# A change to a kernel

A Trainium2 kernel in raw Bass. Each change is traced through the code before it is run; then its result is given, and at the end why.

## The inputs

From the reference program:

~~~python
D_MODEL = 1024
BATCH = 1
SEQ = 256
DEPTH = 2
CTX_LEN = 256
GRID_W = 64
NORM_EPS = 1e-6
N_BRANCHES = 3
GLA_HEADS = 4
GLA_DK = D_MODEL // (2 * GLA_HEADS)
GLA_DV = D_MODEL // GLA_HEADS
GLA_QK = GLA_HEADS * GLA_DK
GLA_V = GLA_HEADS * GLA_DV
GLA_RANK = 16
GLA_TEMP = 16.0
GLA_CHUNK = 64
HEAD_DIM = 128
ATT_Q_HEADS = D_MODEL // HEAD_DIM
ATT_KV_HEADS = ATT_Q_HEADS // 4
ATT_GROUP = ATT_Q_HEADS // ATT_KV_HEADS
ATT_Q = ATT_Q_HEADS * HEAD_DIM
ATT_KV = ATT_KV_HEADS * HEAD_DIM
ROPE_THETA = 10000.0
Q_BLOCK = 128
LRU_WIDTH = D_MODEL
LRU_BLOCKS = 8
LRU_BW = LRU_WIDTH // LRU_BLOCKS
LRU_C = 8.0
LRU_CONV = 4
LRU_CONV_LEFT = 2
D_FF = 2816
FFN_CONV = 3
FFN_CONV_LEFT = 1
IN_SPLITS = (GLA_QK, GLA_QK, GLA_V, GLA_V, GLA_RANK, GLA_RANK,
             ATT_Q, ATT_KV, ATT_KV, LRU_WIDTH, LRU_WIDTH, N_BRANCHES * D_MODEL)
D_IN = 2 * GLA_QK + 2 * GLA_V + 2 * GLA_RANK + ATT_Q + 2 * ATT_KV + 2 * LRU_WIDTH + N_BRANCHES * D_MODEL
~~~

The reference program's inputs, by name, type and shape:

~~~text
x: float32 [1, 256, 1024]
c: float32 [1, 1024]
ctx: float32 [1, 256, 1024]
c_ctx: float32 [1024]
w_ada: float32 [2, 1024, 6144]
b_ada: float32 [2, 6144]
norm_gains: float32 [2, 4, 1024]
w_in: float32 [2, 1024, 9760]
gla_w_decay: float32 [2, 2, 16, 512]
gla_b_decay: float32 [2, 2, 512]
gla_norm_g: float32 [2, 1024]
att_q_norm_g: float32 [2, 128]
att_k_norm_g: float32 [2, 128]
lru_conv_w: float32 [2, 4, 1024]
lru_conv_b: float32 [2, 1024]
lru_w_gates: float32 [2, 2, 2, 8, 128, 128]
lru_b_gates: float32 [2, 2, 2, 1024]
lru_lambda: float32 [2, 2, 1024]
w_branch: float32 [2, 3, 1024, 1024]
w_out: float32 [2, 1024, 1024]
ffn_w_up: float32 [2, 1024, 5632]
ffn_conv_w: float32 [2, 3, 5632]
ffn_conv_b: float32 [2, 5632]
ffn_w_down: float32 [2, 2816, 1024]
~~~

## The kernel

This version passes the check below. Parts that the changes do not touch are left out, as marked.

~~~python
from contextlib import ExitStack
import numpy as np
import concourse.bass as bass
from concourse import mybir
F32 = mybir.dt.float32
F32R = mybir.dt.float32r
I32 = mybir.dt.int32
ALU = mybir.AluOpType
ACT = mybir.ActivationFunctionType
AX_X = mybir.AxisListType.X
P = 128
D_MODEL, SEQ, CTX, DEPTH, GRID_W = 1024, 256, 256, 2, 64
TOK = CTX + SEQ
KT = D_MODEL // P
EPS = 1e-6
HEADS, DK, DV, RANK, TEMP, CHUNK = 4, 128, 256, 16, 16.0, 64
# ... lines 17 to 21 left out
UK, UC = 4, 256
RAW, HI, LEAD = 7, 3, 2
# ... lines 24 to 34 left out
LRP = 32
AK, AC = 2, 512
ADA_SUM = KT // AK
ADA_CHUNKS = DEPTH * 6 * D_MODEL // AC
# ... lines 39 to 48 left out
UNIT, PAIR_UNIT, LAST_UNIT, PAIR_AT = [], {}, {}, {}
# ... lines 50 to 59 left out
for _u, (_, _, _, _, _q) in enumerate(UNIT):
    PAIR_UNIT.setdefault(_q, _u)
    LAST_UNIT[_q] = _u
NQ = len(PAIR_UNIT)
# ... lines 64 to 70 stand in the diff
    mix = [lru + 2 * a + h for a in (1, 3, 5, 7) for h in range(2)] + list(range(y + 2, first_unit(0, "out", 3)))
    ffn = sorted([up + a for a in range(5, 2 * FT, 2)] + [up + a for a in (10, 18, 26, 34)]) + [down + a for a in range(1, 21)]
    return mix, ffn
ADA_MIX, ADA_FFN = ada_edges()
ADA_AT = {u: j for j, u in enumerate(ADA_MIX + ADA_FFN)}
# ... lines 76 to 85 left out
class Chain:
    def __init__(self, eng, sem):
        self.eng, self.sem, self.k = eng, sem, 0
    def link(self, ins):
        ins.then_inc(self.sem, 1)
        self.k += 1
        self.eng.wait_ge(self.sem, self.k)
def build(nc, xt, cvec, crow, weights, w_ada, w_ada_rows, w_gate, w_lr, w_dec, params, rope, out):
    with ExitStack() as ctx:
        def sb(name, shape, dt=F32):
            return ctx.enter_context(nc.sbuf_tensor(name, shape, dt))
        def sem(name):
            return ctx.enter_context(nc.semaphore(name))
# ... lines 99 to 105 left out
        msum = sb("msum", [P, 4, 2])
        mod = sb("mod", [P, DEPTH, 6 * KT, 2])
# ... lines 108 to 122 left out
        def at(name, slot, shape, dt=F32, extra=0):
            size = 4 * int(np.prod(shape[1:]))
            assert slot * SLOT + extra + size <= slots * SLOT, (name, slot, size, slots)
            return nc.alloc_sbuf_tensor_at(name, shape, dt, offset=base + slot * SLOT + extra)
        def tiles(name, slot, n, dt=F32):
            return at(name, slot, [P, n, TOK], dt)
        X, H, WR, WH, M = 0, 8, 24, 24 + 2 * RAW, 24 + 2 * RAW + 2 * HI
        x = tiles("x", X, KT)
        hh, hl = tiles("hh", H, KT, F32R), tiles("hl", H + KT, KT, F32R)
        y2, sq = tiles("y2", H, KT), tiles("sq", H + KT, KT)
        wraw = [at(f"wraw{i}", WR + 2 * i, [P, UK, UC]) for i in range(RAW)]
        wlo = [at(f"wlo{i}", WR + 2 * i, [P, UK, UC], F32R) for i in range(RAW)]
# ... lines 135 to 150 stand in the diff
        av = at("av", M + 16, [P, TOK // P, AKV * HD])
        ak = tiles("ak", M + 18, AKV)
        aq = tiles("aq", M + 20, AQ)
        state = at("state", M + 25, [P, 2, NCH, DV])
        gl_ke, gl_c, gl_ki, gl_ep, gl_qd = (tiles(n, M + 33 + 2 * i, 2)
                                            for i, n in enumerate(("gl_ke", "gl_c", "gl_ki", "gl_ep", "gl_qd")))
# ... lines 157 to 163 stand in the diff
        bh, bl = tiles("bh", M + 20, KT, F32R), tiles("bl", M + 28, KT, F32R)
        xc = tiles("xc", M + 36, BLOCKS)
        asq = [tiles(f"asq{i}", M + 44 + i, 1) for i in range(2)]
        arot = [at(f"arot{i}", s_, [P, 2, SEQ]) for i, s_ in enumerate((M + 46, M + 49))]
        astat = [tiles(f"astat{i}", M + 47 + i, 1) for i in range(2)]
        mixed = tiles("mixed", M + 8, KT)
        ev = tiles("ev", M + 16, 2)
        l_tr = tiles("l_tr", M + 18, 2)
        l_ti, l_a, l_th = (tiles(n, M + 44 + 2 * i, 2) for i, n in enumerate(("l_ti", "l_a", "l_th")))
# ... lines 173 to 182 left out
        fs = [tiles(f"fs{i}", M + 2 * FT + 4 + i, 1) for i in range(2)]
        ps = ctx.enter_context(nc.psum_tensor("ps", [P, 8, 512], F32))
# ... lines 185 to 187 left out
        MOD = [mod[:, l] for l in range(DEPTH)]
        s_in = [sem(f"x_loaded{j}") for j in range(4)]
        s_cin, s_par, s_rope = sem("cond_loaded"), sem("params_loaded"), sem("rope_loaded")
        s_const, s_ready = sem("pool_consts_made"), sem("vector_consts_made")
# ... lines 192 to 198 stand in the diff
        s_csil, s_c32 = sem("cond_silu_made"), sem("padded_cond_made")
        s_crow, s_cond, s_adat = sem("cond_rows_loaded"), sem("cond_rows_silu_made"), sem("ada_tiles_done")
# ... lines 201 to 204 left out
        s_ym, s_gain = sem("branch_scaled"), sem("gains_made")
        s_nt, s_hhi, s_hf, s_h = sem("scaled_made"), sem("h_hi_made"), sem("h_full_made"), sem("h_made")
# ... lines 207 to 213 stand in the diff
        s_keT, s_keTc, s_att, s_attm = sem("keT_done"), sem("keT_copied"), sem("gla_att_done"), sem("gla_att_masked")
        s_kv, s_state, s_o = sem("kv_done"), sem("states_made"), sem("gla_o_done")
# ... lines 216 to 230 left out
        s_c_gain, s_S0 = sem("first_gains_made"), sem("first_sum_copied")
        block = ctx.enter_context(nc.Block())
        def pcol(l, name):
            a, b = PCOLS[name]
            return par[:, l, a:b]
# ... lines 236 to 247 left out
        def wait_pair_taken(eng, l, name, i):
            q = PAIR_AT[l, name, i]
            eng.wait_ge(taken[q % 2], q // 2 + 1)
        def wait_pair_used(eng, q):
            eng.wait_ge(s_used, LAST_UNIT[q] + 1)
# ... lines 253 to 259 left out
        def att_items(l):
            ng = len(segs_of(c0_of(l)))
# ... lines 262 to 279 stand in the diff
                    sp_.wait_ge(s_used if prev == "w" else s_adat, pv + 1)
                if kind == "w":
                    sp_.dma_start(wraw[s][:], weights[v]).then_inc(raw_full[s], 16)
                else:
                    sp_.dma_start(wada[s][:], w_ada_rows[v]).then_inc(raw_full[s], 16)
            for k in range(0, KT, 2):
                sp_.wait_ge(s_x, KT * (2 * DEPTH - 1) + k + 2)
                sp_.dma_start(out[:, k:k + 2], x[:, k:k + 2, CTX:TOK]).then_inc(s_out, 16)
            sp_.wait_ge(s_out, 16 * KT // 2)
        def wait_raw(eng, n):
            eng.wait_ge(raw_full[n % RAW], 16 * (n // RAW + 1))
        @block.gpsimd
        def _(pool):
            pool.dma_start(cin[:], cvec).then_inc(s_cin, 16)
            pool.dma_start(par[:], params).then_inc(s_par, 16)
            pool.dma_start(cs[:], rope).then_inc(s_rope, 16)
# ... lines 296 to 310 left out
            for d, sign in enumerate((1, -1)):
# ... lines 312 to 314 left out
                    select(v, ALU.is_ge, 0.0, (c + 1) * CHUNK - 1, [[0, CHUNK]], -1)
                    select(v, ALU.is_ge, 0.0, sign * c * CHUNK, [[sign, CHUNK]], -sign)
# ... lines 317 to 343 stand in the diff
                    b = BLOCKS * l + n
# ... lines 345 to 351 left out
        def _(act):
            chain = Chain(act, s_c_act)
            link = chain.link
            A_ = nc.scalar.activation
            def hi(u):
                wait_raw(act, RING_W[u])
                if u >= HI:
                    act.wait_ge(s_used, u - HI + 1)
                A_(whi[u % HI][:], wraw[RING_W[u] % RAW][:], ACT.Copy).then_inc(s_hi, 1)
# ... lines 361 to 381 left out
            def evac_first(q):
# ... lines 383 to 387 left out
                if name == "gqk":
                    A_(gqk[:, i, 0, c0:], pair_[:, 0, c0:], ACT.Copy)
                    A_(gqk[:, i, 1, :], pair_[:, 1, :], ACT.Copy).then_inc(done, 1)
# ... lines 391 to 393 left out
                elif name == "akv" and i == 0:
                    A_(ak[:], pair_, ACT.Copy).then_inc(done, 1)
                elif name == "akv":
                    A_(av[:], pair_.rearrange("p a (b c) -> p (a b) c", c=256), ACT.Copy).then_inc(done, 1)
                elif name == "aq":
                    A_(aq[:, 2 * i:2 * i + 2, c0:], pair_[:, :, c0:], ACT.Copy).then_inc(done, 1)
# ... lines 400 to 414 left out
                elif name in ("out", "down"):
                    m = 2 * l + (name == "down")
                    squares, scaled_squares, _ = sums_of[name][min(i, 1)]
                    act.wait_ge(s_gain, 4 * l + (1 if name == "out" else 3) + 1)
# ... lines 419 to 435 left out
            def evac_second(q):
                l, name, i, _, _ = UNIT[PAIR_UNIT[q]]
                c0, two = c0_of(l), slice(2 * i, 2 * i + 2)
                if name == "y":
                    act.wait_ge(s_prod, prod_count(l, "y", i))
                    A_(bh[:, two, c0:], xc[:, two, c0:], ACT.Copy).then_inc(s_evh, 1)
                elif name == "b2":
                    act.wait_ge(s_mix, mix_count(l, "b2", i))
                    A_(mh[:, two, c0:], mixed[:, two, c0:], ACT.Copy, scale=0.5).then_inc(s_evh, 1)
                elif name == "up":
# ... lines 446 to 449 left out
                    A_(fh[:, i, c0:], fa[j][:, 1, c0:], ACT.Copy).then_inc(s_evh, 1)
            def edge(u):
                q = UNIT[u - 1][4] if u and LAST_UNIT[UNIT[u - 1][4]] == u - 1 else -1
                if q >= 0:
                    evac_first(q)
                if u + LEAD < NU and u + LEAD not in LATE:
                    hi(u + LEAD)
                if q >= 0:
                    evac_second(q)
            def root(dst, src, done):
                link(A_(dst, src, ACT.Ln, scale=1.0 / D_MODEL, bias=eps[:]))
                A_(dst, dst, ACT.Exp, scale=-0.5).then_inc(done, 1)
# ... lines 462 to 468 stand in the diff
                            c = slice(s * CTX, (s + 1) * CTX)
# ... lines 470 to 477 stand in the diff
                squares, scaled_squares, _ = sums_of[name][2]
# ... lines 479 to 484 left out
                if not last:
                    act.wait_ge(s_yt, 4 * m + 4)
                    A_(scaled_squares[:, 0, c0:], branches[:, 0], ACT.Square).then_inc(s_tsq, 1)
                    hi(LATE[m])
# ... lines 489 to 495 left out
                root(root1[name][:, c0:], ps[:, 6, c0:], s_r1)
# ... lines 497 to 504 stand in the diff
            A_(csil[:], cin[:], ACT.Silu).then_inc(s_csil, 1)
            act.preload_act_table_set(LN_EXP)
            for l in range(DEPTH):
                c0, segs = c0_of(l), segs_of(c0_of(l))
                def softplus():
                    link(A_(sp[:, 0], pcol(l, "lam"), ACT.Abs))
                    link(A_(sp[:, 0], sp[:, 0], ACT.Exp, scale=-1.0))
                    link(A_(sp[:, 0], sp[:, 0], ACT.Ln, bias=one[:]))
                    A_(sp[:, 1], pcol(l, "lam"), ACT.Relu, scale=-1.0).then_inc(s_sp, 1)
                if l == 0:
# ... lines 515 to 519 left out
                    A_(ssum[:], ps[:, 6], ACT.Copy).then_inc(s_S0, 1)
# ... lines 521 to 527 left out
                u0 = first_unit(l, "gqk")
# ... lines 529 to 543 left out
                def keT_copy(h):
                    act.wait_ge(s_keT, h + HEADS * l + 1)
                    A_(keT[:].rearrange("p d t k -> p d (t k)"), ps[:, 6:8], ACT.Copy).then_inc(s_keTc, 1)
                t_first = c0 // P
                def out_squares(h):
                    act.wait_ge(s_o, h + HEADS * l + 1)
                    for t in range(t_first, TOK // P):
                        ins = A_(go[:, t], ps[:, 4 + t // 2, DV * (t % 2):DV * (t % 2 + 1)], ACT.Square,
                                 accum_out=gstat[:, 0, t:t + 1])
                    link(ins)
# ... lines 554 to 562 stand in the diff
                edge(u0 + 5)
                for h in range(HEADS):
                    u = u0 + 6 + 4 * h
# ... lines 566 to 598 left out
                def probT_copy(k):
                    g, b = items[k][1], k % 2
                    act.wait_ge(s_pt, n0 + k + 1)
                    A_(probT[b][:, 0:2 * g + 2], ps[:, 6:8].rearrange("p a (b c) -> p (a b) c", c=SEQ)[:, 0:2 * g + 2],
                       ACT.Copy).then_inc(s_ptc, 1)
                def out_hi(k):
                    h, g = items[k]
                    act.wait_ge(s_av, n0 + k + 1)
                    A_(bh[:, h, g * CTX:(g + 1) * CTX], ps[:, 6, 0:SEQ], ACT.Copy).then_inc(s_ahi, 1)
# ... lines 608 to 666 left out
                def r_hi(i):
                    wait_pair_taken(act, l, "r", i)
                    act.wait_ge(s_used, first_unit(l, "b1", 3) + i // 2 + 1)
                    A_(bh[:, 2 * i:2 * i + 2, c0:], gqk[:, i, :, c0:], ACT.Copy).then_inc(s_evh, 1)
# ... lines 671 to 701 left out
        def _(dve):
            chain = Chain(dve, s_c_dve)
            link = chain.link
            V = nc.vector
            def lo(u):
                dve.wait_ge(s_hi, u + 1)
                s = RING_W[u] % RAW
                V.tensor_tensor(wlo[s][:], wraw[s][:], whi[u % HI][:].bitcast(F32), ALU.subtract).then_inc(s_lo, 1)
# ... lines 710 to 722 stand in the diff
                if j == 0:
# ... lines 724 to 728 left out
                for s, dst in enumerate((products[:], w[:]) if inside else (PAIR_OUT[0], PAIR_OUT[1])):
                    ins = V.scalar_tensor_tensor(dst, w[:], 1.0, cond[:, s], ALU.mult, ALU.mult,
                                                 accum_out=mod[:, layer, t, s:s + 1])
                ins.then_inc(s_adat, 1)
                if t % 4 == 3:
                    dve.wait_ge(s_adat, j + 1)
                    four = mod[:, layer, t - 3:t + 1, :]
                    V.tensor_tensor(four, four, pcol(layer, "b_ada")[:, t - 3:t + 1, None].broadcast_to([P, 4, 2]), ALU.add)\
                        .then_inc(s_ada, 1)
            def gains(l, n, k0=0, k1=KT):
                m, plus = ((1, 1.0), (2, 0.0), (4, 1.0), (5, 0.0))[n]
                return V.scalar_tensor_tensor(gmod[:, l, n, k0:k1], MOD[l][:, 8 * m + k0:8 * m + k1], plus,
                                              pcol(l, "gains")[:, 8 * n + k0:8 * n + k1, None].broadcast_to([P, k1 - k0, 2]),
                                              ALU.add, ALU.mult)
# ... lines 743 to 749 left out
            def evac_first(q):
# ... lines 751 to 768 left out
                elif name in ("b0", "b1", "b2"):
# ... lines 770 to 772 left out
                    V.scalar_tensor_tensor(dst, ev[:, :, c0:], 1.0, pair_[:, :, c0:], ALU.add, ALU.mult).then_inc(done, 1)
                    if name != "b1":
                        wait_pair_taken(dve, l, name, i)
                        V.tensor_tensor(mixed[:, two, c0:], mixed[:, two, c0:], ev[:, :, c0:], ALU.add).then_inc(s_mix, 1)
# ... lines 777 to 817 left out
            def evac_second(q):
                l, name, i, _, _ = UNIT[PAIR_UNIT[q]]
                c0, two = c0_of(l), slice(2 * i, 2 * i + 2)
                if name == "y":
                    dve.wait_ge(s_evh, split_count(l, name, i))
                    V.tensor_tensor(bl[:, two, c0:], xc[:, two, c0:], bh[:, two, c0:].bitcast(F32), ALU.subtract).then_inc(s_b, 1)
                elif name == "b2":
                    dve.wait_ge(s_evh, split_count(l, "b2", i))
                    V.scalar_tensor_tensor(ml[:, two, c0:], mixed[:, two, c0:], 0.5, mh[:, two, c0:].bitcast(F32),
                                           ALU.mult, ALU.subtract).then_inc(s_b, 1)
# ... lines 828 to 834 left out
            def edge(u):
                q = UNIT[u - 1][4] if u and LAST_UNIT[UNIT[u - 1][4]] == u - 1 else -1
                if q >= 0:
                    evac_first(q)
                if u + LEAD < NU and u + LEAD not in LATE:
                    lo(u + LEAD)
                if u in ADA_AT:
                    ada_tile(ADA_AT[u])
                if q >= 0:
                    evac_second(q)
# ... lines 845 to 849 left out
            def low_tile(n, k, src, c0):
                dve.wait_ge(s_hf, KT * n + k + 1)
                V.tensor_tensor(hl[:, k, c0:], src[:, k, c0:], hh[:, k, c0:].bitcast(F32), ALU.subtract).then_inc(s_h, 1)
            def branch_tile(m, k, src, name, c0):
                V.tensor_tensor(src[:, k, c0:], src[:, k, c0:], root1[name][:, c0:], ALU.mult).then_inc(s_ym, 1)
            def residual_tile(m, k, src, c0):
                dve.wait_ge(s_ym, KT * m + k + 1)
                V.tensor_tensor(x[:, k, c0:], x[:, k, c0:], src[:, k, c0:], ALU.add).then_inc(s_x, 1)
            def boundary(l, name):
                m, c0, q = 2 * l + (name == "down"), c0_of(l), PAIR_AT[l, name, 3]
                u0 = LAST_UNIT[q] + 1
# ... lines 861 to 866 left out
                if m == 2 * DEPTH - 1:
                    add_first_tile(0, s_tsq, 2 * m + 1).then_inc(s_tadd, 1)
                    dve.wait_ge(s_r1, m + 1)
                    for k in range(0, KT, 2):
# ... lines 871 to 876 left out
                        V.tensor_tensor(x[:, k:k + 2, c0:], x[:, k:k + 2, c0:], two, ALU.add).then_inc(s_x, 2)
# ... lines 878 to 895 left out
                V.tensor_tensor(ssum[:, c0:], w, ssum[:, c0:], ALU.add).then_inc(s_S, 1)
# ... lines 897 to 908 left out
            V.memset(csil32[:], 0.0).then_inc(s_ready, 1)
# ... lines 910 to 914 left out
            V.tensor_copy(csil32[:, :, 0:2], csil[:]).then_inc(s_c32, 1)
            for j in range(4):
                dve.wait_ge(s_sq, j + 1)
                if j:
                    ins = V.tensor_tensor(sq[:, 0:2], sq[:, 0:2], sq[:, 2 * j:2 * j + 2], ALU.add)
                    link(ins) if j < 3 else ins.then_inc(s_xs, 1)
            dve.wait_ge(s_par, 16)
            for l in range(DEPTH):
                c0, segs = c0_of(l), segs_of(c0_of(l))
                W = TOK - c0
                u0 = first_unit(l, "gqk")
                def softplus():
                    link(V.tensor_scalar(hbias[:], pcol(l, "b_gate"), 0.5, None, ALU.mult))
                    dve.wait_ge(s_sp, l + 1)
                    link(V.tensor_tensor(sp[:, 0], sp[:, 0], sp[:, 1], ALU.add))
# ... lines 930 to 933 left out
                else:
                    def scaled(k):
# ... lines 936 to 970 stand in the diff
                def decay_min(h):
                    n = h + HEADS * l
                    dve.wait_ge(s_ga, n + 1)
                    for d in range(2):
                        ins = V.tensor_scalar(gl_c[:, d], ps[:, 4 + d], pcol(l, "b_dec")[:, h * 2 + d:h * 2 + d + 1], 0.0,
                                              ALU.add, ALU.min)
# ... lines 977 to 1006 left out
                def mask_att(h):
# ... lines 1008 to 1019 left out
                    V.tensor_tensor(atts[:, 0, c0:], attm[:, 0, c0:], attm[:, 1, c0:], ALU.add).then_inc(s_attm, 1)
# ... lines 1021 to 1044 left out
                def norm_out(h):
                    dve.wait_ge(s_oT, h + HEADS * l + 1)
                    for v in range(2):
                        ins = V.tensor_scalar(gqk[:, h, v, c0:], ps[:, 6 + v, c0:],
                                              pcol(l, "g_gla")[:, h * 2 + v:h * 2 + v + 1], None, ALU.mult)
# ... lines 1050 to 1058 stand in the diff
                decayed_k(0)
                edge(u0 + 5)
                decayed_q(0)
                for h in range(HEADS):
                    u = u0 + 6 + 4 * h
# ... lines 1064 to 1090 left out
                def tile_rope(t, bank):
# ... lines 1092 to 1097 left out
                    V.tensor_tensor(v, arot[n % 2][:, 0], arot[n % 2][:, 1], ALU.add).then_inc(s_arope, 1)
# ... lines 1099 to 1112 left out
                def out_lo(k):
# ... lines 1114 to 1116 left out
                    V.tensor_tensor(bl[:, h, c], ps[:, 6, 0:SEQ], bh[:, h, c].bitcast(F32), ALU.subtract).then_inc(s_alo, 1)
# ... lines 1118 to 1159 left out
                def lru_h(n):
# ... lines 1161 to 1169 left out
                    V.tensor_tensor(xc[:, n, c0:], l_h[:, 0, c0:], l_h[:, 1, c0:], ALU.add).then_inc(s_lh, 1)
# ... lines 1171 to 1189 left out
                    if a - 2 in LRU_AT:
                        lru_h(LRU_AT.index(a - 2))
# ... lines 1192 to 1210 stand in the diff
        @block.tensor
        def _(pe):
# ... lines 1213 to 1226 stand in the diff
                if name in ("b0", "b1", "b2"):
                    return bh, bl
                return {"out": (mh, ml), "down": (fh, fl)}.get(name, (hh, hl))
            def ready(l, name, i, h):
# ... lines 1231 to 1241 left out
                elif name == "down":
                    pe.wait_ge(s_b, split_count(l, "up", min(UK * (h + 1), FT) - 1))
            def part(u, k):
# ... lines 1245 to 1267 left out
                else:
                    r = k // 2 if k < 4 else k - 4
                    x_ = x_lo if k in (1, 3) else x_hi
# ... lines 1271 to 1279 left out
            def parts(u, a, b):
                for k in range(a, b):
                    part(u + k // 6, k % 6)
            def tile_part(u, kk, n, steps):
                l, name, i, h, q = UNIT[u]
                c0, dst, s, k = c0_of(l), PAIR[q % 2], RING_W[u] % RAW, UK * h + kk
                if kk == 0 and 0 in steps:
                    if h == 0 and q >= 2:
                        pe.wait_ge(taken[q % 2], q // 2)
                    pe.wait_ge(s_hi, u + 1)
                if 0 in steps:
                    pe.wait_ge(s_hhi, KT * n + k + 1)
                for part in steps:
                    w, x_ = ((whi[u % HI], hh), (whi[u % HI], hl), (wlo[s], hh))[part]
                    if part == 1:
                        pe.wait_ge(s_h, KT * n + k + 1)
                    if part == 2 and kk == 0:
                        pe.wait_ge(s_lo, u + 1)
                    for r in range(2):
                        c = 0 if name == "gqk" and r == 1 else c0
                        ins = mm(dst[:, r, c:], w[:, kk, r * P:(r + 1) * P], x_[:, k, c:], start=k == 0 and part == 0,
                                 stop=k == KT - 1 and part == 2)
# ... lines 1302 to 1326 stand in the diff
                pe.wait_ge(s_tadd, 2 * m + (1 if m == 2 * DEPTH - 1 else 2))
                mm(ps[:, bank, c0:], ones[:], sums_of[name][0][j][:, 0, c0:], start=True, stop=False)
            def last_sum(l, name, bank, j):
# ... lines 1330 to 1332 left out
                mm(ps[:, bank, c0:], ones[:], sums_of[name][2][j][:, 1, c0:], start=False, stop=True).then_inc(done, 1)
# ... lines 1334 to 1349 left out
            for l in range(DEPTH):
                c0, segs = c0_of(l), segs_of(c0_of(l))
                if l == 0:
# ... lines 1353 to 1355 left out
                    for k in range(2):
                        ins = mm(ps[:, 6], ones[:], sq[:, k], start=k == 0, stop=k == 1)
                    ins.then_inc(s_stat, 1)
                    ada_pick(0)
                    first_rounds(1)
                    ada_pick(1)
                t_first = c0 // P
                u0 = first_unit(l, "gqk")
# ... lines 1364 to 1371 stand in the diff
                    pe.wait_ge(s_go, n * 2 + 1)
# ... lines 1373 to 1375 left out
                    for d in range(2):
                        for t in range(TOK // P):
# ... lines 1378 to 1425 left out
                def out_transposes(h):
# ... lines 1427 to 1429 left out
                    for v in range(2):
                        for t in range(t_first, TOK // P):
# ... lines 1432 to 1449 stand in the diff
                    if h:
                        out_transposes(h - 1)
                    parts(u, 2, 4)
                    gla_att(h)
                    parts(u, 4, 5)
                    ke_transposes(h)
                    parts(u, 5, 8)
# ... lines 1457 to 1474 left out
                def tile_stat(t, bank):
                    n, c = A_TILES * l + t, att_from(l, t)
                    pe.wait_ge(s_asq, n + 1)
                    mm(ps[:, bank, c:], ones[:], asq[n % 2][:, 0, c:], start=True, stop=True).then_inc(s_asd, 1)
                def tile_swap(t, bank):
                    n = A_TILES * l + t
                    pe.wait_ge(s_anorm, n + 1)
                    mm(ps[:, bank, 0:SEQ], swap[:], att_tile(t)[:, CTX:], start=True, stop=True).then_inc(s_arot, 1)
# ... lines 1483 to 1603 left out
def lay_out(inputs):
# ... lines 1605 to 1609 left out
    weights, w_ada, w_gate, w_lr = [], [], [], []
    for l in range(DEPTH):
# ... lines 1612 to 1616 left out
        parts = {
# ... lines 1618 to 1622 left out
            "up": units(g["ffn_w_up"][l], [np.concatenate([tile(0, t), tile(D_FF, t)]) for t in range(FT)]),
            "down": units(g["ffn_w_down"][l], pair(0)[:4]),
        }
        for _, name, i, h, _ in (v for v in UNIT if v[0] == l):
# ... lines 1627 to 1636 stand in the diff
    for l in range(DEPTH):
        fw = g["ffn_conv_w"][l].reshape(3, 2, FT, P).transpose(0, 2, 1, 3).reshape(-1, P).T
        fb = g["ffn_conv_b"][l].reshape(2, FT, P).transpose(1, 0, 2).reshape(-1, P).T
        params.append(np.concatenate([
            cols(g["b_ada"][l]), pieces(g["norm_gains"][l]),
            g["gla_b_decay"][l].reshape(2, HEADS, P).transpose(1, 0, 2).reshape(-1, P).T,
            cols(g["gla_norm_g"][l]),
            np.stack([g["att_q_norm_g"][l]] * AQ + [g["att_k_norm_g"][l]] * AKV, 1),
# ... lines 1645 to 1651 left out
    cvec = np.stack([g["c_ctx"], g["c"][0]], 1).reshape(KT, P, 2).transpose(1, 0, 2)
    axis_dim = HD // 2
    inv_freq = (1.0 / 10000.0 ** (np.arange(0, axis_dim, 2, dtype=np.float32) / np.float32(axis_dim))).astype(np.float32)
    t = np.arange(SEQ)
    ang = np.concatenate([np.outer(inv_freq, p.astype(np.float32)) for p in (t // GRID_W, t // GRID_W, t % GRID_W,
                                                                            t % GRID_W)])
    rope = np.stack([np.cos(ang), np.sin(ang)], 1).astype(np.float32)
    return {
# ... lines 1660 to 1666 stand in the diff
    from concourse.bass_utils import run_bass_kernel_spmd as _run
    nc = _bacc.Bacc("TRN2", target_bir_lowering=False, num_devices=1)
    arrays, args = {}, []
    for name, a in lay_out(inputs).items():
        a = np.ascontiguousarray(a)
        arrays[f"in_{name}"] = a
        args.append(nc.dram_tensor(f"in_{name}", a.shape, mybir.dt.from_np(a.dtype), kind="ExternalInput").ap())
    args.append(nc.dram_tensor("out_x", (P, KT, SEQ), F32, kind="ExternalOutput").ap())
# ... lines 1675 to 1678 left out
~~~

## The check

Each version is built for the chip and then run in the instruction-level simulator with its race detector on. The run must end, and the outputs must be finite and agree with the reference within bounds. A version can fail by a data race, a semaphore race, a deadlock, NaN or inf, wrong values, a read of memory that it has not written, or a refusal by the build. The simulator fills memory that was never written with NaN and refuses most reads of bytes that still belong to an earlier tile.

## Change 1, to the kernel above

~~~diff
--- before.py
+++ after.py
@@ -64,7 +64,7 @@
 def first_unit(l, name, i=0):
     return PAIR_UNIT[PAIR_AT[l, name, i]]
 ADA_CHUNK = [0, 2, 1, 3] + list(range(4, ADA_CHUNKS))
-ADA_FIRST = 4
+ADA_FIRST, SUBS, SUB = 4, 8, 256
 ADA_TILE = [divmod(4 * ADA_CHUNK[k] + j, 6 * KT) for k in range(ADA_FIRST, ADA_CHUNKS) for j in range(4)]
 def ada_edges():
     lru, y, up, down = (first_unit(0, n) for n in ("g0", "y", "up", "down"))
@@ -135,16 +135,14 @@
         wada = [at(f"wada{i}", WR + 2 * i, [P, AK, AC]) for i in range(RAW)]
         C = M + 51
         cs, scanmask = at("cs", C, [P, 2, SEQ]), at("scanmask", C + 1, [P, NCH, CHUNK])
-        wdec = at("wdec", C + 2, [2 * LRP, HEADS * DK])
+        wdec = at("wdec", C + 2, [P, 2, HEADS * DK])
         cond = at("cond", C, [P, 2, AK, AC])
         csil32 = at("csil32", M + 35, [P, KT, 32])
         products = at("products", M, [P, AK, AC])
         whi = [at(f"whi{i}", WH + 2 * i, [P, UK, UC], F32R) for i in range(HI)]
-        ada_first = [at(f"ada_first{i}", M + 8 * i, [P, ADA_SUM, AK, AC]) for i in range(4)]
+        ada_first = [at(f"ada_first{i}", M + 4 * i, [P, 2, UK, SUB]) for i in range(SUBS)]
         nt0 = tiles("nt0", M + 36, KT)
         lrw = at("lrw", M + 20, [P, KT, 2, RANK])
-        lrh = at("lrh", M + 21, [P, KT, P], F32R)
-        lrl = at("lrl", M + 23, [P, KT, P], F32R)
         ada_rows = at("ada_rows", M + 50, [P, AC])
         gqk = at("gqk", M, [P, HEADS, 2, TOK])
         gv = at("gv", M + 8, [P, TOK // P, HEADS * DV])
@@ -157,7 +155,7 @@
         keT = at("keT", M + 43, [P, 2, TOK // P, P])
         attm = tiles("attm", M + 45, 2)
         go = at("go", M + 47, [P, TOK // P, DV])
-        lr = at("lr", M + 49, [2 * LRP, TOK])
+        lr = at("lr", M + 49, [P, TOK])
         atts = tiles("atts", M + 50, 1)
         prob = [tiles(f"prob{i}", M + 8 + 2 * i, 2) for i in range(2)]
         probT = [at(f"probT{i}", M + 12 + 2 * i, [P, TOK // P, SEQ]) for i in range(2)]
@@ -192,7 +190,7 @@
         raw_full = [sem(f"raw_full{i}") for i in range(RAW)]
         s_hi, s_lo, s_used = sem("w_hi_made"), sem("w_lo_made"), sem("w_unit_used")
         s_gate = sem("gate_weights_full")
-        ada_full = [sem(f"ada_first_full{i}") for i in range(4)]
+        ada_full = [sem(f"ada_first_full{i}") for i in range(SUBS)]
         s_round, s_rowc = sem("ada_rounds_done"), sem("ada_rows_copied")
         s_red, s_ada = sem("ada_columns_done"), sem("ada_columns_taken")
         taken = [sem("pair0_taken"), sem("pair1_taken")]
@@ -207,7 +205,6 @@
         s_x = sem("x_updated")
         s_sp, s_c4 = sem("softplus_parts_made"), sem("softplus_made")
         s_lrw, s_wdec = sem("lr_weights_loaded"), sem("decay_weights_loaded")
-        s_lrz, s_lrh, s_lrl = sem("lr_pad_zeroed"), sem("lr_hi_made"), sem("lr_lo_made")
         s_lrp, s_lr, s_amz = sem("lr_done"), sem("lr_copied"), sem("att_mask_zeroed")
         s_gz, s_ga, s_gl, s_gm = sem("decay_logits_done"), sem("abs_made"), sem("ln_made"), sem("min_made")
         s_gc, s_ge, s_go, s_qd = sem("cum_made"), sem("decay_exps_made"), sem("decayed_k_made"), sem("decayed_q_made")
@@ -262,18 +259,14 @@
             return (0 if l == 0 else 16), [(h, g) for h in range(AQ) for g in range(2 - ng, 2)]
         LATE = [first_unit(l, n) + 1 for l in range(DEPTH) for n in ("gqk", "up")][1:]
         def load_first(eng, k, r):
-            eng.dma_start(ada_first[k][:, r], w_ada[ADA_SUM * ADA_CHUNK[k] + r]).then_inc(ada_full[k], 16)
+            eng.dma_start(ada_first[k][:, r], w_ada[2 * k + r]).then_inc(ada_full[k], 16)
         @block.sync
         def _(sp_):
             for j in range(4):
                 sp_.dma_start(x[:, 2 * j:2 * j + 2], xt[:, 2 * j:2 * j + 2]).then_inc(s_in[j], 16)
-            for r in (2, 3):
-                load_first(sp_, 1, r)
             for n, (kind, v) in enumerate(RING):
-                if n == LEAD:
-                    for k in (2, 3):
-                        for r_ in (2, 3):
-                            load_first(sp_, k, r_)
+                for k in range(2, 6) if n == LEAD else range(6, SUBS) if n == LEAD + 1 else ():
+                    load_first(sp_, k, 1)
                 s = n % RAW
                 if n >= RAW:
                     prev, pv = RING[n - RAW]
@@ -317,27 +310,19 @@
             assert made == CONSTS
             for l in range(DEPTH):
                 if l:
-                    pool.wait_ge(s_ada, ADA_CHUNKS)
+                    pool.wait_ge(s_ada, SUBS + ADA_CHUNKS - ADA_FIRST)
                     pool.dma_start(cs[:], rope).then_inc(s_rope, 16)
                     nc.gpsimd.memset(scanmask[:], 1.0).then_inc(s_mask, 1)
                     pool.wait_ge(s_mask, 1)
                     nc.gpsimd.memset(scanmask[:, :, 0:1], 0.0).then_inc(s_mask, 1)
-                for d in range(2):
-                    pool.dma_start(wdec[d * LRP:d * LRP + RANK, :], w_dec[l, d]).then_inc(s_wdec, 16)
                 if l:
+                    pool.dma_start(wdec[:], w_dec[l]).then_inc(s_wdec, 16)
                     pool.wait_ge(s_used, first_unit(l, "gqk"))
                 else:
                     pool.wait_ge(s_round, 8)
                 pool.dma_start(lrw[:], w_lr[l]).then_inc(s_lrw, 16)
-                nc.gpsimd.memset(lrh[:].bitcast(F32), 0.0).then_inc(s_lrz, 1)
-                nc.gpsimd.memset(lrl[:].bitcast(F32), 0.0).then_inc(s_lrz, 1)
-                lrh_, lrl_ = (v[:, :, 0:2 * LRP].rearrange("p k (d c) -> p k d c", c=LRP)[:, :, :, 0:RANK]
-                              for v in (lrh, lrl))
-                pool.wait_ge(s_lrz, 2 * l + 2)
-                pool.wait_ge(s_lrw, 16 * (l + 1))
-                nc.gpsimd.tensor_copy(lrh_, lrw[:]).then_inc(s_lrh, 1)
-                pool.wait_ge(s_lrh, l + 1)
-                nc.gpsimd.tensor_tensor(lrl_, lrw[:], lrh_.bitcast(F32), ALU.subtract).then_inc(s_lrl, 1)
+                if l == 0:
+                    pool.dma_start(wdec[:], w_dec[l]).then_inc(s_wdec, 16)
                 pool.wait_ge(s_on, HEADS * (l + 1))
                 pool.dma_start(wgate[:], w_gate[BLOCKS * l]).then_inc(s_gate, 16)
                 for n in range(BLOCKS):
@@ -462,7 +447,7 @@
             def make_h(l, n, src, c0):
                 shift, gain, u0 = (3, 2, first_unit(l, "up")) if n % 2 else (0, 0, first_unit(l, "gqk"))
                 for k in range(KT):
-                    act.wait_ge(s_gain, 4 * l + gain + 1) if n else act.wait_ge(s_c_gain, 1 + k // UK)
+                    act.wait_ge(s_gain, 4 * l + gain + 1) if n else act.wait_ge(s_c_gain, 1 + k // 2)
                     act.wait_ge(s_nt, KT * n + k + 1)
                     for dst, done in ((hh, s_hhi), (src, s_hf)):
                         for s in segs_of(c0):
@@ -470,8 +455,8 @@
                             ins = A_(dst[:, k, c], src[:, k, c], ACT.Identity, scale=gmod[:, l, gain, k, s:s + 1],
                                      bias=MOD[l][:, 8 * shift + k, s:s + 1])
                         ins.then_inc(done, 1)
-                    if k == 2 or k == 4:
-                        hi(u0 + 1 + k // 2)
+                    if k in ((2, 4) if n else (4, 5)):
+                        hi(u0 + (1 + k // 2 if n else k - 2))
             def boundary(l, name):
                 m, c0, q = 2 * l + (name == "down"), c0_of(l), PAIR_AT[l, name, 3]
                 last, pair_ = m == 2 * DEPTH - 1, PAIR[q % 2]
@@ -497,8 +482,8 @@
                 if not last:
                     act.wait_ge(s_S, m + 1)
                     root(root2[name][:, c0:], ssum[:, c0:], s_r2)
-            for k, pieces in enumerate((range(4), range(2), range(2), range(2))):
-                for r in pieces:
+            for k in range(SUBS):
+                for r in range(2) if k < 2 else range(1):
                     load_first(act, k, r)
             act.wait_ge(s_cin, 16)
             act.wait_ge(s_ready, READY)
@@ -554,9 +539,9 @@
                     link(A_(gstat[:, 1, t_first:], gstat[:, 0, t_first:], ACT.Ln, scale=1.0 / DV, bias=eps[:]))
                     A_(gstat[:, 1, t_first:], gstat[:, 1, t_first:], ACT.Exp, scale=-0.5).then_inc(s_orstd, 1)
                 edge(u0 + 2)
+                edge(u0 + 3)
                 act.wait_ge(s_lrp, l + 1)
-                A_(lr[:], ps[0:2 * LRP, 7, :], ACT.Copy).then_inc(s_lr, 1)
-                edge(u0 + 3)
+                A_(lr[:], ps[:, 7, :], ACT.Copy).then_inc(s_lr, 1)
                 decay_logs(0)
                 edge(u0 + 4)
                 decay_exps(0)
@@ -710,13 +695,14 @@
             def copy_rows(k):
                 dve.wait_ge(s_round, 2 * k + 2)
                 dve.wait_ge(s_red, k) if k else None
-                V.tensor_copy(ada_rows[:], ps[:, 5 + 2 * (k % 2), :]).then_inc(s_rowc, 1)
+                V.tensor_copy(ada_rows[:, 0:SUB], ps[:, 5 + 2 * (k % 2), 0:SUB]).then_inc(s_rowc, 1)
             def take_mod(k):
                 dve.wait_ge(s_red, k + 1)
-                layer, t = divmod(4 * ADA_CHUNK[k], 6 * KT)
-                link(V.tensor_reduce(msum[:], ps[:, 4, :].rearrange("p (f j c) -> p f c j", f=4, j=4)[:, :, 0:2], AX_X, ALU.add))
-                V.tensor_tensor(mod[:, layer, t:t + 4, :], msum[:],
-                                pcol(layer, "b_ada")[:, t:t + 4, None].broadcast_to([P, 4, 2]), ALU.add).then_inc(s_ada, 1)
+                t = KT * (k % 2) + k // 2 * 2
+                link(V.tensor_reduce(msum[:, 0:2], ps[:, 4, 0:SUB].rearrange("p (f j c) -> p f c j", f=2, j=4)[:, :, 0:2], AX_X,
+                                     ALU.add))
+                V.tensor_tensor(mod[:, 0, t:t + 2, :], msum[:, 0:2],
+                                pcol(0, "b_ada")[:, t:t + 2, None].broadcast_to([P, 2, 2]), ALU.add).then_inc(s_ada, 1)
             def ada_tile(j):
                 layer, t = ADA_TILE[j]
                 w = wada[RING_A[j] % RAW]
@@ -936,35 +922,40 @@
                         scaled_tile(0, k, nt0, 0, root2["down"])
                     def first_low(k):
                         low_tile(0, k, nt0, 0)
-                        if k == 2 or k == 4:
-                            lo(u0 + 1 + k // 2)
+                    def first_gains(k):
+                        take_mod(k)
+                        dve.wait_ge(s_ada, k + 1)
+                        gains(0, 0, k - 1, k + 1).then_inc(s_c_gain, 1)
+                        scaled(k - 1)
+                        scaled(k)
                     copy_rows(0)
                     take_mod(0)
                     copy_rows(1)
-                    scaled(0)
-                    take_mod(1)
-                    dve.wait_ge(s_ada, 2)
-                    gains(0, 0, 0, UK).then_inc(s_c_gain, 1)
+                    first_gains(1)
+                    copy_rows(2)
                     lo(0)
-                    scaled(1)
+                    take_mod(2)
                     first_low(0)
+                    copy_rows(3)
                     lo(1)
-                    scaled(2)
-                    copy_rows(2)
                     first_low(1)
-                    scaled(3)
-                    take_mod(2)
+                    first_gains(3)
+                    copy_rows(4)
+                    take_mod(4)
                     first_low(2)
-                    copy_rows(3)
+                    copy_rows(5)
                     first_low(3)
-                    take_mod(3)
-                    dve.wait_ge(s_ada, 4)
-                    gains(0, 0, UK, KT).then_inc(s_c_gain, 1)
-                    scaled(4)
-                    for k in range(UK, KT):
-                        if k + 1 < KT:
-                            scaled(k + 1)
-                        first_low(k)
+                    first_gains(5)
+                    copy_rows(6)
+                    take_mod(6)
+                    lo(u0 + 2)
+                    first_low(4)
+                    copy_rows(7)
+                    lo(u0 + 3)
+                    first_low(5)
+                    first_gains(7)
+                    first_low(6)
+                    first_low(7)
                     dve.sem_inc(s_gain, 1)
                 def chunks(v):
                     return v.rearrange("p (n c) -> p n c", c=CHUNK)
@@ -1050,9 +1041,9 @@
                     ins.then_inc(s_on, 1)
                 edge(u0 + 2)
                 softplus()
+                edge(u0 + 3)
                 dve.wait_ge(s_lrp, l + 1)
                 V.memset(attm[:], 0.0).then_inc(s_amz, 1)
-                edge(u0 + 3)
                 decay_min(0)
                 decay_sums(0)
                 edge(u0 + 4)
@@ -1192,19 +1183,19 @@
                 for u in range(first_unit(l, "y", 1), first_unit(l, "up")):
                     edge(u)
                     if l == 0 and u == first_unit(0, "g2", 3):
-                        dve.wait_ge(s_ada, 6)
+                        dve.wait_ge(s_ada, SUBS + 2)
                         gains(0, 1).then_inc(s_gain, 1)
                     if l == 0 and u == first_unit(0, "out", 1):
-                        dve.wait_ge(s_ada, 10)
+                        dve.wait_ge(s_ada, SUBS + 6)
                         gains(0, 2).then_inc(s_gain, 1)
                 boundary(l, "out")
                 for u in range(first_unit(l, "up") + 2, first_unit(l, "down", 3) + DOWN_UNITS):
                     edge(u)
                     if l == 0 and u == first_unit(0, "up", 8):
-                        dve.wait_ge(s_ada, 12)
+                        dve.wait_ge(s_ada, SUBS + 8)
                         gains(0, 3).then_inc(s_gain, 1)
                     if l == 0 and u == ADA_FFN[-1]:
-                        dve.wait_ge(s_ada, ADA_CHUNKS)
+                        dve.wait_ge(s_ada, SUBS + ADA_CHUNKS - ADA_FIRST)
                         for n in range(4):
                             gains(1, n).then_inc(s_gain, 1)
             boundary(DEPTH - 1, "down")
@@ -1213,14 +1204,13 @@
             mm = nc.tensor.matmul
             def ada_round(k, r):
                 for j in range(4):
-                    w = ada_first[k][:, 2 * r + j // 2]
-                    ins = mm(ps[32 * j:32 * j + 32, 5 + 2 * (k % 2), :], csil32[:, 4 * r + j, :], w[:, j % 2, :],
+                    ins = mm(ps[32 * j:32 * j + 32, 5 + 2 * (k % 2), 0:SUB], csil32[:, 4 * r + j, :], ada_first[k][:, r, j, :],
                              start=r == 0, stop=r == 1, tile_position=(0, 32 * j))
                 ins.then_inc(s_round, 1)
             def ada_pick(k):
                 pe.wait_ge(s_rowc, k + 1)
                 pe.wait_ge(s_ada, k) if k else None
-                for f in range(AC // P):
+                for f in range(SUB // P):
                     ins = nc.tensor.transpose(ps[:, 4, f * P:(f + 1) * P], ada_rows[:, f * P:(f + 1) * P], ident[:])
                 ins.then_inc(s_red, 1)
             def operands(name):
@@ -1302,25 +1292,37 @@
                 if kk == UK - 1 and 2 in steps:
                     ins.then_inc(s_used, 1)
             def first_rounds(k):
-                pe.wait_ge(ada_full[k], 64)
+                pe.wait_ge(ada_full[k], 32)
                 ada_round(k, 0)
                 ada_round(k, 1)
             def first_pairs(u, n):
-                for kk in range(UK + 1):
+                def step(kk, which):
                     for p in range(2):
-                        if kk < UK:
-                            tile_part(u + p, kk, n, (0,))
-                    if kk == 0:
-                        continue
-                    for p in range(2):
-                        tile_part(u + p, kk - 1, n, (1, 2))
-                    if n == 0:
-                        if kk in (2, 3):
-                            ada_pick(kk)
-                        if kk < 3:
-                            first_rounds(kk + 1)
-                for p, kk in ((0, 0), (0, 1), (1, 0), (0, 2), (1, 1), (0, 3), (1, 2), (1, 3)):
+                        tile_part(u + p, kk, n, which)
+                if n == 0:
+                    first_rounds(2)
+                    ada_pick(2)
+                step(0, (0,))
+                for kk in range(UK):
+                    if n == 0 and kk in (0, 2):
+                        first_rounds(kk + 3)
+                    if kk + 1 < UK:
+                        step(kk + 1, (0,))
+                    if n == 0 and kk in (0, 2):
+                        ada_pick(kk + 3)
+                    step(kk, (1, 2))
+                    if n == 0 and kk == 0:
+                        first_rounds(4)
+                    if n == 0 and kk == 1:
+                        ada_pick(4)
+                if n == 0:
+                    first_rounds(6)
+                    ada_pick(6)
+                for s, (p, kk) in enumerate(((0, 0), (0, 1), (1, 0), (0, 2), (1, 1), (0, 3), (1, 2), (1, 3))):
                     tile_part(u + 2 + p, kk, n, (0, 1, 2))
+                    if n == 0 and s == 0:
+                        first_rounds(7)
+                        ada_pick(7)
             SUM_BANKS = ((6, 0), (7, 1), (5, 2))
             def early_sum(l, name, bank, j):
                 m, c0 = 2 * l + (name == "down"), c0_of(l)
@@ -1364,8 +1366,7 @@
                 def decays(h):
                     n = h + HEADS * l
                     for d in range(2):
-                        ins = mm(ps[:, 4 + d], wdec[d * LRP:d * LRP + RANK, h * DK:(h + 1) * DK],
-                                 lr[d * LRP:d * LRP + RANK, :], start=True, stop=True)
+                        ins = mm(ps[:, 4 + d], wdec[:, d, h * DK:(h + 1) * DK], lr[:], start=True, stop=True)
                     ins.then_inc(s_gz, 1)
                 def ke_transposes(h):
                     n = h + HEADS * l
@@ -1432,18 +1433,19 @@
                             ins = nc.tensor.transpose(ps[:, 6 + v, t * P:(t + 1) * P], go[:, t, v * P:(v + 1) * P], ident[:])
                     ins.then_inc(s_oT, 1)
                 first_pairs(u0, 2 * l)
-                pe.wait_ge(s_lrh, l + 1)
-                for x_ in (hh, hl):
-                    for k in range(KT):
-                        mm(ps[:, 7, :], lrh[:, k, :], x_[:, k, :], start=k == 0 and x_ is hh, stop=False)
-                pe.wait_ge(s_lrl, l + 1)
-                for k in range(KT):
-                    ins = mm(ps[:, 7, :], lrl[:, k, :], hh[:, k, :], start=False, stop=k == KT - 1)
+                pe.wait_ge(s_lrw, 16 * (l + 1))
+                pe.wait_ge(s_hf, KT * (2 * l + 1))
+                for r in range(2):
+                    for j in range(4):
+                        k = 4 * r + j
+                        ins = mm(ps[32 * j:32 * j + 32, 7, :], lrw[:, k].rearrange("p d c -> p (d c)"), nt0[:, k, :],
+                                 start=r == 0, stop=r == 1, tile_position=(0, 32 * j))
                 ins.then_inc(s_lrp, 1)
+                parts(u0 + 4, 0, 2)
                 pe.wait_ge(s_lr, l + 1)
-                pe.wait_ge(s_wdec, 32 * (l + 1))
+                pe.wait_ge(s_wdec, 16 * (l + 1))
                 decays(0)
-                parts(u0 + 4, 0, 12)
+                parts(u0 + 4, 2, 12)
                 for h in range(HEADS):
                     u = u0 + 6 + 4 * h
                     parts(u, 0, 2)
@@ -1627,10 +1629,15 @@
             u = UNITS_OF(name) * i + h
             weights.append(parts[name][u:u + 1])
         if l == 0:
-            w_ada.append(g["w_ada"][0].reshape(ADA_SUM, AK, P, 6 * D_MODEL // AC, AC)[:, :, :, 0:ADA_FIRST]
-                         .transpose(3, 0, 2, 1, 4).reshape(ADA_FIRST * ADA_SUM, P, AK, AC))
+            for s in range(SUBS):
+                a = P * (KT * (s % 2) + s // 2 * 2)
+                w_ada.append(g["w_ada"][0][:, a:a + SUB].reshape(2, UK, P, SUB).transpose(0, 2, 1, 3))
         w_gate.append(g["lru_w_gates"][l].reshape(4, BLOCKS, P, P).transpose(1, 2, 0, 3))
         w_lr.append(w_in[:, lr0:lr0 + 2 * RANK].reshape(KT, P, 2, RANK).transpose(1, 0, 2, 3))
+    w_dec = np.zeros((DEPTH, 4, 2, RANK, 2, HEADS * DK), np.float32)
+    for d in range(2):
+        w_dec[:, :, d, :, d] = g["gla_w_decay"][:, None, d]
+    w_dec = w_dec.reshape(DEPTH, P, 2, HEADS * DK)
     cols = lambda v: v.reshape(-1, P).T
     pieces = lambda v: np.concatenate([cols(r) for r in v], 1)
     params = []
@@ -1660,7 +1667,7 @@
         "xt": stream, "cvec": cvec, "crow": crow, "weights": np.concatenate(weights), "w_ada": np.concatenate(w_ada),
         "w_ada_rows": np.stack(w_ada_rows),
         "w_gate": np.concatenate(w_gate),
-        "w_lr": np.stack(w_lr), "w_dec": g["gla_w_decay"], "params": np.stack(params, 1), "rope": rope,
+        "w_lr": np.stack(w_lr), "w_dec": w_dec, "params": np.stack(params, 1), "rope": rope,
     }
 def kernel(**inputs):
     import concourse.bacc as _bacc
~~~

### Trace

1. Hunks in order.
 - Constants: `SUBS, SUB = 8, 256`.
 - Buffers: `wdec` becomes [128, 2, 512]. `ada_first` becomes eight tiles [P, 2, 4, 256] at `M + 4 * i`. `lrh` and `lrl` go. `lr` gets 128 partitions.
 - Semaphores: eight `ada_full`; `s_lrz`, `s_lrh` and `s_lrl` go.
 - Loads: `load_first` takes `w_ada[2 * k + r]`; the sync queue issues r=1 for k=2..5 and then 6..7; ACT issues the rest.
 - Pool: the `s_ada` bound changes, `wdec` is one DMA per layer, the hi/lo split of `lrw` goes, and `pool.wait_ge(s_round, 8)` stays.
 - ACT: `make_h` gain waits and `hi` places move, and the `lr` copy is full height and follows edge u0+3.
 - DVE: `copy_rows`, `take_mod` and the first-layer order change, edges move, `s_ada` bounds change.
 - PE: `ada_round` with N=256, `ada_pick` with two transposes, `first_rounds` waits 32, a new `first_pairs`, the low-rank product in four column tiles of bank 7, `decays` with K=128, and `parts` is split.
 - Host: `w_ada`, `w_dec`.

2. Slot size. `tiles(name, slot, n)` is n rows of TOK fp32, and X=0, H=8 for KT=8 tiles, so a slot is 512·4 = 2048 B. One `ada_first` tile is 2·4·256·4 = 8192 B = 4 slots. The tiles cover M..M+31: tile 0 M..M+3, tile 4 M+16..M+19, tile 5 M+20..M+23, tile 7 M+28..M+31. `csil32` (M+35) and `nt0` (M+36..M+43) lie clear of them.

3. Does `wdec` fit? 2·512·4 = 4096 B, slots M+53 and M+54. `cond` at C=M+51 is 8192 B, M+51..M+54, and already has that extent. Space closes. Who fills `cond` and after which wait stands in omitted lines.

4. First-layer loads. ACT issues k=0,1 with r=0,1 and r=0 for k=2..7; sync issues r=1 for k=2..7. Each `ada_full[k]` gets 32, and PE waits 32, the full total, so both halves have landed. The host list gives two [P,4,256] rows per s, index 2k+r. Matches.

5. Columns. Host a = 128·(8·(s%2) + s//2·2); `take_mod` t = 8·(k%2) + 2·(k//2). For k=3: t=10, a=1280, the second gain pair. `gains(0, 0, 2, 4)` reads mod columns 10..11 and shifts stay 2..3. `make_h` waits `1 + k // 2`: k=2 asks 2, given by `first_gains(3)`; k=7 asks 4, given by `first_gains(7)`. Agrees.

6. Can the interleaving deadlock?
 - PE: rounds 2, pick 2, step 0, rounds 3, step 1, pick 3.
 - DVE: `first_gains(1)` releases ACT k=0,1; `copy_rows(2)` needs `s_round` 6, `take_mod(2)` needs `s_red` 3, `first_low(0)` needs `s_hf` 1, and `copy_rows(3)` needs 8, which PE gives before pick 3. `lo(1)` follows, and PE's step(0,(1,2)) can go.
 - Middle: step(2,(0,)) needs `s_hhi` 3, so gain count 2, so `first_gains(3)` with `s_red` 4, already given by pick 3. Pick 5 needs `s_rowc` 6; `copy_rows(5)` needs `s_round` 12 from rounds 5, issued before.
 - Tail: tile_part(u+2, 0) needs `s_hi` 3, from ACT at k=4, gain count 3, from `first_gains(5)` with `s_red` 6. `lo(u0 + 2)` and `first_low(4)` both precede `copy_rows(7)`, whose round 16 comes just after. `hi(u0 + 3)` needs `s_used` 1, given in step(3,(1,2)).
 No cycle is seen.

7. Banks 5 and 7. Rounds k rewrite the bank of k−2. Rounds 5 follow pick 3 (`s_rowc` 4), and rounds 7 follow pick 6. The low-rank product writes bank 7 after pick 7, which waits `s_rowc` 8, so `copy_rows(7)` has completed. Pick k rewrites bank 4 after `s_ada` ≥ k, hence after the reduce of `take_mod(k-1)`. Ordered.

8. Who may still hold slot M+20 when `lrw` lands? `lrw = at("lrw", M + 20, [P, KT, 2, RANK])` is 8·2·16·4 = 1024 B, the first half of slot M+20. That is `ada_first[5][:, 0, 0, :]`, 256·4 = 1024 B exactly, the moving operand of `ada_round(5, 0)` for j=0.
 In layer 0 the Pool queue does `pool.wait_ge(s_round, 8)` and then `pool.dma_start(lrw[:], w_lr[l])`. Each `ada_round` increments `s_round` once, two per k. Before the change 8 was every round of four chunks. Now the total is 16, and 8 is reached at `ada_round(3, 1)`; rounds 9 and 10 are k=4, and 11 and 12 are k=5.

9. Does another wait hold that DMA past round 11? The printed Pool code after the constants has none: the `wdec` load of layer 0 comes after the `lrw` load, and the `s_lrz` waits are gone. Omitted Pool lines build constants before the loop; `ident` is needed by `ada_pick(0)`, so those lines cannot be waiting for rounds of k=5. At the eighth increment PE still has step(1,(0,)), pick 3, step(0,(1,2)), rounds 4, step(2,(0,)), pick 4, step(1,(1,2)) ahead of `first_rounds(5)`. PE waits on `s_lrw` only after `first_pairs`. Thus the DMA write and the PE read of the same 1024 B per partition have no order between them, and the write likely lands first and spoils a shift/gain piece. The fill of `ada_first[5]` by the ACT queue also has no order with this DMA; the Trainium skill's DMA page says DMAs are ordered for the author only by completion semaphores, and nothing has awaited `ada_full[5]` by round 8.

10. Low-rank product. `lrw[:, k]` gives M=32, output quadrant 32j, `start` at r=0 and `stop` at r=1. The skill's PSUM page says clearing is per bank and quadrant, so the four groups are independent. `w_dec` repeats over the four quadrants, zero off its own direction, so K=128 with `lr` sums the partials. `nt0` has full h at `s_hf` 8(2l+1). Whether layer 1's source is also `nt0` is in omitted lines.

11. Late bounds. 80 ada tiles give 20 increments; 8 + 20 = 28 = `SUBS + ADA_CHUNKS - ADA_FIRST`. The former 6, 10, 12 become 10, 14, 16, each four higher. Correct.

12. Weighing. The new order, banks and counts close. The uncorrected `s_round` bound of 8 leaves the `lrw` DMA unordered with the PE read of `ada_first[5]` on every run. Wrong shift values would follow from it, but the race detector should meet the unordered pair first. Forecast: a data race in SBUF at slot M+20.

Verdict before the run: it fails with a data race (chance of passing: 4 in 100).

### Result

The version failed with a data race.

~~~text
RaceCondition: Single-core race (core 0)
WRITE(lrw_93) without proper synchronization with prior op WRITE(ada_first5_89) that updates ada_first_full5 to 16, but this WRITE only waited on ada_first_full5 >= 0. Both are SDMA packets (numbered per (queue, engine) ring, over the whole run, in the order their producers registered them): prior is packets on HWDGE queue of Activation (qActDynamicHW) engines 0,1,2,3,4,5,6,7,8,9,10,11,12,13,14,15 (#7 on engine 0); current is packets on SWDGE queue 0 (qPoolDynamic) engines 0,1,2,3,4,5,6,7,8,9,10,11,12,13,14,15 (#3 on engine 0): different DMA queues, and nothing but a waited semaphore orders pa [cut]
Prior Instruction I-1146 : ACT DMACopy out=[dt.float32@ada_first5_89_set:[[2048, 128], [1, 1024]]] in=[dt.float32@in_w_ada_set+1310720:[[1024, 128], [1, 1024]]] queue=qActDynamicHW mode=Copy oob_is_err=True cce_op=AluOpType.bypass single_packet=False ant_dge_precooked=True  update:S[ada_first_full5]+=16
Current Instruction I-1093 :  PL DMACopy wait:S[ada_rounds_done]>=8 out=[dt.float32@lrw_93_set:[[256, 128], [1, 256]]] in=[dt.float32@in_w_lr_set:[[256, 128], [1, 256]]] queue=qPoolDynamic mode=Copy oob_is_err=True cce_op=AluOpType.bypass single_packet=False ant_dge_precooked=False  update:S[lr_weights_loaded]+=16
~~~

## Trying a fix

Steps 8 and 9 found this: the message's `lrw` write, with `ada_rounds_done` >= 8, meets the ACT fill of `ada_first5`. The wait must cover that fill and its PE reads; rounds 11 and 12 follow `ada_full[5]` >= 32, so the bound is 12.

~~~diff
--- before.py
+++ after.py
@@ -320,5 +320,5 @@
                     pool.wait_ge(s_used, first_unit(l, "gqk"))
                 else:
-                    pool.wait_ge(s_round, 8)
+                    pool.wait_ge(s_round, 12)
                 pool.dma_start(lrw[:], w_lr[l]).then_inc(s_lrw, 16)
                 if l == 0:
~~~

Count 12 comes after both rounds of chunk 5, so the fill and the reads of slot M+20 precede the `lrw` DMA. PE issues those rounds before it waits on `s_lrw` or `s_wdec`, so the later bound adds no cycle. Tiles 6 and 7 lie at M+24 and above, clear of `lrw`. The remaining risk is a hidden second fault, chiefly whether `nt0` holds layer 1's h, which rests on left-out lines. A pass is likely. Chance of passing: 87 in 100.

The patched version passed the check.

The run confirms that a bound of 12 closes the race and hides no second fault in the simulator; the patched version was not run on a chip. The patch cures the fault. It gives up the start of the `lrw` load between the eighth and the twelfth increment. The shared bytes forbid that start only up to the eleventh: `lrw` covers `ada_first[5][:, 0, 0, :]`, which `ada_round(5, 0)` reads and `ada_round(5, 1)` does not, and both come after the wait for `ada_full[5]`. A bound of 11 would therefore order the same bytes, and 12 adds one round of margin. The forecast's doubt about `nt0` in layer 1 was a guess at left-out lines; the pass shows no fault there.

## Why change 1 failed

The deciding rule is that the writes of two DMAs on different queues are not ordered by their issue, and are ordered when the first one's completion semaphore has been awaited, directly or through a chain of waits, before the second is issued; the Trainium skill's DMA page gives the completion semaphore as the ordering that a kernel author has. Before the change slot M+20 belonged to `ada_first[2]`, and 8 was the last of all rounds, so the old wait covered that tile's fill and reads.

A chip would be exposed too (not run): either the fill corrupts `lrw`, or `lrw` corrupts chunk 5 if it lands before its read.

The trace in hindsight. The forecast was right, by the real cause. Steps 8 and 9 decided it.

Step 9 is false in "pick 4, step(1,(1,2))": `step(kk, (1, 2))` runs first, then `ada_pick(4)`.

Step 12 is false in "Wrong shift values": for k=5, t = 8·1 + 4 = 12, so columns 12 and 13 are gains.

Step 9's claim about the constants rested on left-out Pool lines; the message's "this WRITE only waited on ada_first_full5 >= 0" settles it, since a wait for a round of k=5 would have carried the 32 of `ada_full[5]` with it. Steps 3 and 10 left the fill of `cond` and layer 1's source open; the pass of the patched version shows no fault there in the simulator.

To carry over. When a change splits work into more pieces, recompute every wait on the piece counter, including unchanged lines on other queues that reuse the pieces' memory, and check that the awaited count falls after the last fill and read of the overlapped bytes.
